# A change to a kernel

A Trainium2 kernel in Tile. Each change is traced through the code before it is run; then its result is given, and at the end why.

## The inputs

From the reference program:

~~~python
D_MODEL = 1024
BATCH = 1
SEQ = 1024
DEPTH = 1
MLA_HEADS = 8
MLA_Q_RANK = 384
MLA_KV_RANK = 256
MLA_NOPE = 64
MLA_ROPE = 32
MLA_V = 64
MLA_WIDTH = MLA_HEADS * MLA_V
ROPE_THETA = 10000.0
Q_BLOCK = 128
GLA_HEADS = 4
GLA_HEAD_K = 64
GLA_HEAD_V = 128
GLA_DK = GLA_HEADS * GLA_HEAD_K
GLA_DV = GLA_HEADS * GLA_HEAD_V
GLA_GATE_RANK = 16
GLA_GATE_NORMALIZER = 16.0
GLA_CHUNK = 64
PLE_DIM = 256
EPS = 1e-6
IN_SPLITS = (
    MLA_Q_RANK,
    MLA_KV_RANK,
    MLA_ROPE,
    MLA_WIDTH,
    GLA_DK,
    GLA_DK,
    GLA_DV,
    GLA_GATE_RANK,
    GLA_DV,
    D_MODEL,
    D_MODEL,
)
IN_WIDTH = sum(IN_SPLITS)
kernel_name = 'hybrid_mla_gla_gated_merge_ple'
_drawn_inputs = setup_inputs
def setup_inputs(seed: int = 0) -> dict:
    key = jax.random.key(seed)
    ks = jax.random.split(key, 24)
    f32 = jnp.float32
    def w(k, shape, fan_in):
        return jax.random.normal(k, shape, f32) * (fan_in ** -0.5)
    def gain(k, shape):
        return 1.0 + 0.02 * jax.random.normal(k, shape, f32)
    x = jax.random.normal(ks[0], (BATCH, SEQ, D_MODEL), f32)
    p = jax.random.normal(ks[1], (DEPTH, BATCH, SEQ, PLE_DIM), f32)
    offs = jax.random.randint(ks[2], (BATCH, 1), 0, 4096, dtype=jnp.int32)
    positions = offs + jnp.arange(SEQ, dtype=jnp.int32)[None, :]
    return {
        'x': x,
        'p': p,
        'positions': positions,
        'norm_in_g': gain(ks[3], (DEPTH, D_MODEL)),
        'w_in': w(ks[4], (DEPTH, D_MODEL, IN_WIDTH), D_MODEL),
        'q_norm_g': gain(ks[5], (DEPTH, MLA_Q_RANK)),
        'w_uq': w(ks[6], (DEPTH, MLA_Q_RANK, MLA_HEADS * (MLA_NOPE + MLA_ROPE)), MLA_Q_RANK),
        'kv_norm_g': gain(ks[7], (DEPTH, MLA_KV_RANK)),
        'w_ukv': w(ks[8], (DEPTH, MLA_KV_RANK, MLA_HEADS * (MLA_NOPE + MLA_V)), MLA_KV_RANK),
        'w_gk_up': w(ks[9], (DEPTH, GLA_GATE_RANK, GLA_DK), GLA_GATE_RANK),
        'b_gk': 0.1 * jax.random.normal(ks[10], (DEPTH, GLA_DK), f32),
        'gla_norm_g': gain(ks[11], (DEPTH, GLA_HEAD_V)),
        'w_mla_br': w(ks[12], (DEPTH, MLA_WIDTH, D_MODEL), MLA_WIDTH),
        'w_gla_br': w(ks[13], (DEPTH, GLA_DV, D_MODEL), GLA_DV),
        'w_out': w(ks[14], (DEPTH, D_MODEL, D_MODEL), D_MODEL),
        'w_ple': w(ks[15], (DEPTH, PLE_DIM, D_MODEL), PLE_DIM),
        'ple_norm_g': gain(ks[16], (DEPTH, D_MODEL)),
        'ple_gate_norm_g': gain(ks[17], (DEPTH, D_MODEL)),
        'w_ple_gate': w(ks[18], (DEPTH, D_MODEL, D_MODEL), D_MODEL),
        'final_norm_g': gain(ks[19], (D_MODEL,)),
    }
def setup_inputs(seed=0):
    import zlib
    import numpy as np
    out = dict(_drawn_inputs(seed))
    spreads = {}
    factors = {'norm_in_g': 4.885,
     'q_norm_g': 8.0,
     'kv_norm_g': 8.0,
     'b_gk': 4.464,
     'gla_norm_g': 29.001,
     'ple_norm_g': 50.168,
     'ple_gate_norm_g': 64.0,
     'final_norm_g': 8.024}
    for name, (base, spread) in spreads.items():
        noise = np.random.default_rng([zlib.crc32(name.encode()), seed]).standard_normal(out[name].shape)
        drawn = base * np.exp(spread * noise) if base else spread * noise
        out[name] = __import__('jax').numpy.asarray(drawn.astype(out[name].dtype))
    for name, factor in factors.items():
        out[name] = (out[name] * factor).astype(out[name].dtype)
    return out
~~~

## The kernel

This version passes the check below. Parts that the changes do not touch are left out, as marked.

~~~python
import math
import numpy as np
import concourse.bass as bass
import concourse.tile as tile
from concourse import mybir
F32 = mybir.dt.float32
F32R = mybir.dt.float32r
I32 = mybir.dt.int32
AF = mybir.ActivationFunctionType
ALU = mybir.AluOpType
PSUM = bass.MemoryType.PSUM
DRAM = bass.MemoryType.DRAM
P = 128
S = 1024
D = 1024
HALF = 512
EPS = 1e-6
HEADS = 8
SCALE = (64 + 32) ** -0.5
NSLOT = 35
NMORE = 4
NTMP = 6
NG = 6
V_IN, V_Q, V_KV, V_BGK, V_GLA, V_PLE, V_PG, V_FIN = 0, 8, 11, 13, 15, 16, 24, 32
NVEC = 40
C_ID, C_GM, C_CM, C_RST, C_FREQ, C_SGN = 0, 128, 256, 1280, 1792, 1793
NCST = 1795
MAGIC = 12582912.0
TWO_PI = 2.0 * math.pi
def _pieces(v):
    a = np.float64(v)
    out = []
    for _ in range(2):
        m, e = math.frexp(a)
        p = math.ldexp(round(math.ldexp(m, 12)), e - 12)
        out.append(p)
        a = a - p
    out.append(float(np.float32(a)))
    return out
def hybrid_kernel(tc, a, out):
    nc = tc.nc
    from contextlib import ExitStack
    with ExitStack() as ctx:
        sp = ctx.enter_context(tc.tile_pool(name="slots", bufs=1))
        cp = ctx.enter_context(tc.tile_pool(name="cst", bufs=1))
        tp = ctx.enter_context(tc.tile_pool(name="tmp", bufs=NTMP))
        sm = ctx.enter_context(tc.tile_pool(name="small", bufs=4))
        dr = ctx.enter_context(tc.tile_pool(name="scratch", bufs=1, space=DRAM))
# ... lines 49 to 52 left out
        def uid(name):
            count[0] += 1
            return f"{name}_{count[0]}"
        def alloc(dt=F32, name="t"):
            i = free.pop(0)
            t = pools[i >= NSLOT].tile([P, S], dt, tag=f"s{i}", name=uid(name))
            held[id(t)] = (i, t)
            return t
        def drop(*ts):
            for t in ts:
                if id(t) in held:
                    i, _ = held.pop(id(t))
                    free.append(i)
        def big(dt, name):
            return sp.tile([P, 8 * S], dt, tag="big", name=name)
        def t2(name, dt=F32):
            return tp.tile([P, HALF], dt, tag="t2", name=uid(name))
        def small(name, w, dt=F32, bufs=4):
            return sm.tile([P, w], dt, tag=f"{name}{w}", name=uid(name), bufs=bufs)
        def f(t):
            return t.bitcast(F32)
        def hs(h):
            return slice(h * HALF, (h + 1) * HALF)
        ident = cp.tile([P, P], F32, name="ident")
        ones = cp.tile([P, P], F32, name="ones")
        wm0 = cp.tile([P, NVEC + 128], F32, name="wm0")
        vec = wm0[:, 0:NVEC]
        fs = cp.tile([P, 3], F32, name="fs")
        rx = cp.tile([P, 8], F32, name="rx")
        nc.gpsimd.memset(ones, 1.0)
        ones_r = cp.tile([P, P], F32R, name="ones_r")
        nc.scalar.activation(ones_r, ones, AF.Copy)
        warm = cp.tile([P, 1], F32, name="warm")
        nc.scalar.activation(warm, ones[:, 0:1], AF.Exp)
        def col(c):
            return vec[:, c : c + 1]
        def psum_pool(tags, ps):
            def get(tag, name="ps"):
                w, bufs = tags[tag]
                return ps.tile([P, w], F32, tag=tag, name=uid(name), bufs=bufs)
            return get
        def split(dst_hi, dst_lo, src, eng=None):
            nc.scalar.activation(dst_hi, src, AF.Copy)
            (eng or nc.vector).tensor_tensor(dst_lo, src, f(dst_hi), op=ALU.subtract)
        def split_gain(dst_hi, dst_lo, src, g):
            nc.scalar.activation(dst_hi, src, AF.Copy, scale=g)
            nc.vector.scalar_tensor_tensor(dst_lo, src, g, f(dst_hi), op0=ALU.mult, op1=ALU.subtract)
        def load_w(src, w, eng=None):
            raw = alloc(F32, "wr")
            nc.sync.dma_start(raw[:, :w], src)
            hi = alloc(F32R, "wh")
            lo = hi[:, HALF:S] if w <= HALF else alloc(F32R, "wl")
            split(hi[:, :w], lo[:, :w], raw[:, :w], eng)
            drop(raw)
            return hi, lo
        def mm3(ps, lh, ll, rh, rl, first, last):
            nc.tensor.matmul(ps, lh, rh, start=first, stop=False)
            nc.tensor.matmul(ps, lh, rl, start=False, stop=False)
            nc.tensor.matmul(ps, ll, rh, start=False, stop=last)
        def bank(get, hi, lo, w, c0, kts, xh, xl, h, evict, tag="d"):
            ps = get(tag, "d")
            n = len(kts)
            for i, kt in enumerate(kts):
                c = slice(c0 + kt * w, c0 + kt * w + w)
                mm3(ps[:w], hi[:, c], lo[:, c], xh[kt][:, hs(h)], xl[kt][:, hs(h)], i == 0, i == n - 1)
            evict(h, ps)
        def stream(get, jobs, xh, xl, primed=None, ahead=1, order=None):
            order = order or [(n, h) for n in range(len(jobs)) for h in range(2)]
            ws, todo = {}, list(dict.fromkeys(n for n, _ in order))
            if primed:
                ws[todo.pop(0)] = primed
            def fetch():
                if todo:
                    n = todo.pop(0)
                    ws[n] = load_w(jobs[n][0], jobs[n][1] * jobs[n][2])
            while len(ws) < ahead:
                fetch()
            yield
            left = dict.fromkeys(range(len(jobs)), 2)
            for n, h in order:
                src, w, nk, evict = jobs[n]
                if left[n] == 2:
                    fetch()
                bank(get, *ws[n], w, 0, range(nk), xh, xl, h, evict)
                left[n] -= 1
                if not left[n]:
                    drop(*ws.pop(n))
                yield
        def newton(dst, ss, n, w):
            v = small("nv", w)
            nc.vector.tensor_scalar(v, ss, 1.0 / n, EPS, op0=ALU.mult, op1=ALU.add)
            yi = small("ny", w, I32)
            nc.vector.tensor_scalar(yi, v.bitcast(I32), 1, None, op0=ALU.logical_shift_right)
            nc.vector.tensor_scalar(yi, yi, -1, 1597463007, op0=ALU.mult, op1=ALU.add)
            y = yi.bitcast(F32)
            for it in range(3):
                t = small("nt", w)
                nc.vector.tensor_tensor(t, y, y, op=ALU.mult)
                nc.vector.scalar_tensor_tensor(t, t, -0.5, v, op0=ALU.mult, op1=ALU.mult)
                o = dst if it == 2 else small("nz", w)
                nc.vector.scalar_tensor_tensor(o, t, 1.5, y, op0=ALU.add, op1=ALU.mult)
                y = o
        def newton1(dst, s1, s2, n):
            v = small("mv", 1)
            nc.vector.tensor_scalar(v, s1, s2, 0.5 / n, op0=ALU.add, op1=ALU.mult)
            yi = small("my", 1, I32)
            nc.vector.tensor_scalar(yi, v.bitcast(I32), 1, None, op0=ALU.logical_shift_right)
            nc.vector.tensor_scalar(yi, yi, -1, 1593268703 - 2**31, op0=ALU.mult, op1=ALU.add)
            y = yi.bitcast(F32)
            for it in range(3):
                t = small("mt", 1)
                nc.vector.tensor_scalar(t, y, y, v, op0=ALU.mult, op1=ALU.mult)
                o = dst if it == 2 else small("mz", 1)
                nc.vector.tensor_scalar(o, t, 1.5, y, op0=ALU.subtract, op1=ALU.mult)
                y = o
        def rstd_rows(get, tag, acc, n, r):
            pr = get(tag, "ss")
            for tb in range(8):
                nc.tensor.matmul(pr[:, tb : tb + 1], acc[:, tb * P : (tb + 1) * P], ones[:, 0:1], start=True, stop=True)
            newton(r, pr[:, :8], n, 8)
        def rstd_parts(r):
            rh, rl = small("rh", 8, F32R, bufs=2), small("rl", 8, bufs=2)
            nc.scalar.activation(rh, r, AF.Copy)
            nc.vector.tensor_tensor(rl, r, f(rh), op=ALU.subtract)
            return f(rh), rl
        def rstd_bcast(get, tag, parts, h):
            pb = get(tag, "rb")[:, :HALF]
            for i, r in enumerate(parts):
                dg = t2("dg", F32R)
                nc.vector.tensor_tensor(
                    dg.rearrange("p (t c) -> p t c", c=P),
                    ident.unsqueeze(1).to_broadcast([P, 4, P]),
                    r[:, 4 * h : 4 * h + 4].unsqueeze(2).to_broadcast([P, 4, P]),
                    op=ALU.mult,
                )
                nc.tensor.matmul(pb, ones_r, dg, start=i == 0, stop=i == 1)
            return pb
        d_e = [dr.tile([P, S], F32, name=f"d_e{m}") for m in range(8)]
        d_gm = [dr.tile([P, S], F32, name=f"d_gm{m}") for m in range(4)]
        d_ta = [dr.tile([P, S], F32, name=f"d_ta{m}") for m in range(8)]
        d_tb = [dr.tile([P, S], F32, name=f"d_tb{m}") for m in range(8)]
        d_rc = [dr.tile([1, HALF], F32, name=f"d_rc{n}") for n in range(16)]
        d_rq = [[dr.tile([P, S], F32, name=f"d_rq{g}{y}") for y in range(2)] for g in range(2)]
        d_zb = [dr.tile([P, S], F32, name=f"d_zb{m}") for m in range(8)]
        W_GQ, W_GK, W_GG, W_GM, W_MA, W_CQ, W_CKV, W_MB = 0, 2, 4, 8, 12, 20, 23, 25
        def job(i, evict):
            return (a["w_in"][i * P : (i + 1) * P, :], P, 8, evict)
# ... lines 200 to 203 left out
        gk = [gqkv[:, (2 + t) * S : (3 + t) * S] for t in range(2)]
        def vtok(tb):
            return gqkv[:, 4 * S + tb * HALF : 4 * S + (tb + 1) * HALF]
        with tc.tile_pool(name="ps0", bufs=1, space=PSUM) as ps0:
            get = psum_pool({"d": (HALF, 6), "u": (HALF, 2)}, ps0)
            def ev_misc(h, ps):
                nc.vector.tensor_tensor(kr[:, hs(h)], ps, rb[:, hs(h)], op=ALU.mult)
            def ev_q(t):
                def ev(h, ps):
                    nc.vector.scalar_tensor_tensor(gq[t][:, hs(h)], ps, 0.125, rb[:, hs(h)], op0=ALU.mult, op1=ALU.mult)
                return ev
            def ev_k(t):
                def ev(h, ps):
                    nc.vector.tensor_tensor(gk[t][:, hs(h)], ps, rb[:, hs(h)], op=ALU.mult)
                return ev
# ... lines 219 to 221 left out
            for _ in range(4):
                nc.tensor.matmul(pw.rearrange("p (t c) -> p t c", c=P), ones_r, ones_r.unsqueeze(1).to_broadcast([P, 4, P]), start=True, stop=True)
            nc.sync.dma_start(wm0, a["w_misc"][:, 0 : NVEC + 128])
            xh, xl, xT = [], [], []
            acc = [alloc(F32, "xacc"), alloc(F32, "xacc")]
            first = stream(get, jobs, xh, xl)
            for k in range(8):
                t = alloc(F32, "xT")
                if k == 0:
# ... lines 231 to 235 left out
                    split(w0[0][:, 0:128], w0[1][:, 0:128], wm0[:, NVEC : NVEC + 128])
                else:
                    nc.sync.dma_start(t, a["xT"][k * P : (k + 1) * P, :])
                xh.append(alloc(F32R, f"xh{k}"))
                xl.append(alloc(F32R, f"xl{k}"))
                if k == 0:
# ... lines 242 to 244 left out
                    drop(wr)
                else:
                    split_gain(xh[k], xl[k], t, col(V_IN + k))
                xT.append(t)
# ... lines 249 to 252 left out
            for k in range(8):
                if k < 2:
                    nc.scalar.activation(acc[k], xT[k], AF.Square)
                else:
                    nc.scalar.activation(xT[k], xT[k], AF.Square)
                    eng = nc.gpsimd if k % 2 == 0 else nc.vector
                    eng.tensor_tensor(acc[k % 2], acc[k % 2], xT[k], op=ALU.add)
            nc.vector.tensor_tensor(acc[0], acc[0], acc[1], op=ALU.add)
            drop(*xT)
            rstd_rows(get, "u", acc[0], D, rx)
            drop(*acc)
            parts = rstd_parts(rx)
            for h in range(2):
                pb = rstd_bcast(get, "u", parts, h)
                nc.scalar.activation(rb[:, hs(h)], pb, AF.Copy)
            for h in range(2):
                bank(get, *w0, P, 0, range(8), xh, xl, h, ev_misc)
            drop(*w0)
            for _ in first:
# ... lines 272 to 279 left out
            split(up_h, up_l, up)
            for r, part in enumerate((up_h, up_l, up_h, up_l)):
                nc.sync.dma_start(f(wgk[16 * r : 16 * r + 16]), f(part[16 * r : 16 * r + 16]))
            gci = alloc(I32, "gci")
            nc.sync.dma_start(gci[:, :HALF], a["cmask"])
            gm16 = f(gci[:, HALF : HALF + P])
            nc.sync.dma_start(gm16, a["cst"][:, C_GM : C_GM + P])
            glow = alloc(F32R, "glow")
            nc.scalar.activation(glow[64:128], kr[64:128], AF.Copy)
            nc.vector.tensor_tensor(glow[96:128], kr[96:128], f(glow[96:128]), op=ALU.subtract)
            bt = [alloc(F32, f"b{t}") for t in range(2)]
            order = [(h, t) for h in range(2) for t in range(2)]
            ms = {}
            for h, t in order:
                pz = get("u", "z")
                e_, ms[h, t] = bt[t][:, hs(h)], t2("zm")
                nc.tensor.matmul(pz, wgk[:, t * P : (t + 1) * P], glow[64:128, hs(h)], start=True, stop=True)
                nc.scalar.activation(e_, pz, AF.Abs, bias=col(V_BGK + t))
                nc.vector.tensor_scalar(ms[h, t], pz, col(V_BGK + t), 0.0, op0=ALU.add, op1=ALU.min)
            for t in range(2):
                nc.scalar.activation(bt[t], bt[t], AF.Exp, scale=-1.0)
            for t in range(2):
                nc.scalar.activation(bt[t], bt[t], AF.Ln, bias=1.0)
            for h, t in order:
                m_ = ms[h, t]
                nc.vector.tensor_tensor(m_, m_, bt[t][:, hs(h)], op=ALU.subtract)
                nc.vector.tensor_tensor_scan(bt[t][:, hs(h)], rst, m_, 0.0, op0=ALU.mult, op1=ALU.add)
            drop(glow, gcst, wg)
            cs = [alloc(F32, "cs") for _ in range(2)]
            def rope_tables():
                nc.sync.dma_start(fs, a["cst"][:, C_FREQ : C_FREQ + 3])
# ... lines 311 to 314 left out
                drop(posi)
                nc.vector.tensor_scalar(ang, ang, fs[:, 0:1], None, op0=ALU.mult)
                kk = alloc(F32, "kk")
                for step in (2048.0, 1.0):
                    yield
                    nc.vector.tensor_scalar(kk, ang, 1.0 / (TWO_PI * step), MAGIC, op0=ALU.mult, op1=ALU.add)
                    nc.vector.tensor_scalar(kk, kk, MAGIC, None, op0=ALU.subtract)
                    for c in _pieces(TWO_PI * step):
                        yield
                        nc.vector.scalar_tensor_tensor(ang, kk, -c, ang, op0=ALU.mult, op1=ALU.add)
                pi_f = 3.1415925
                nc.vector.tensor_scalar(ang, ang, pi_f, -pi_f, op0=ALU.min, op1=ALU.max)
                nc.scalar.activation(cs[0], ang, AF.Sin, scale=0.5)
                nc.scalar.activation(cs[1], ang, AF.Sin, scale=fs[:, 1:2])
                nc.scalar.activation(kk[32:64], ang[32:64], AF.Sin, scale=fs[32:64, 2:3])
                nc.vector.tensor_tensor(cs[0], cs[0], cs[0], op=ALU.mult)
                yield
                nc.vector.tensor_scalar(cs[0], cs[0], -2.0, 1.0, op0=ALU.mult, op1=ALU.add)
                nc.vector.tensor_tensor(kr[0:32], kr[0:32], cs[0][0:32], op=ALU.mult)
                nc.vector.tensor_tensor(kk[0:32], kr[32:64], kk[32:64], op=ALU.mult)
                yield
                nc.vector.tensor_tensor(kr[0:32], kr[0:32], kk[0:32], op=ALU.add)
                split(krt[0:32], krt[32:64], kr[0:32])
                nc.scalar.activation(krt[64:96], f(krt[0:32]), AF.Copy, scale=0.5)
                nc.scalar.activation(krt[96:128], f(krt[32:64]), AF.Copy, scale=0.5)
                drop(ang, kk, kr)
                yield
            krt = alloc(F32R, "krt")
            rope = rope_tables()
            wv += [load_w(a["w_gv"][:, j * S : (j + 1) * S], S) for j in range(2, 4)]
            for tb in range(8):
                ps = get("d", "gv")
                for kt in range(8):
                    hi, lo = wv[kt // 2]
                    c = slice((kt % 2) * HALF, (kt % 2 + 1) * HALF)
                    xs = slice(tb * P, (tb + 1) * P)
                    mm3(ps, xh[kt][:, xs], xl[kt][:, xs], hi[:, c], lo[:, c], kt == 0, kt == 7)
                nc.scalar.activation(vtok(tb), ps, AF.Copy, scale=rx[:, tb : tb + 1])
                for _ in range(2):
                    next(rope, None)
            for hi, lo in wv:
                drop(hi, lo)
        with tc.tile_pool(name="psG", bufs=1, space=PSUM) as psG:
            gctx = ExitStack()
            gp = gctx.enter_context(tc.tile_pool(name="gtmp", bufs=NG))
            get = psum_pool({"d": (HALF, 2), "L": (S, 2), "o": (HALF, 1), "u": (HALF, 1)}, psG)
            def g2(name, dt=F32):
                return gp.tile([P, HALF], dt, tag="g2", name=uid(name))
            def state_tile(t):
                return gp.tile([P, P], F32, tag=f"st{t}", name=uid("st"), bufs=6)
            sg = [alloc(F32, f"sg{m}") for m in range(4)]
            def scaled(h, ps):
                z = t2("z")
                nc.vector.tensor_tensor(z, ps, rb[:, hs(h)], op=ALU.mult)
                return z
            def halved(h, ps):
                z = t2("z")
                nc.vector.scalar_tensor_tensor(z, ps, 0.5, rb[:, hs(h)], op0=ALU.mult, op1=ALU.mult)
                return z
            def ev_gg(m):
                def ev(h, ps):
                    z, th = halved(h, ps), t2("th")
                    nc.scalar.activation(th, z, AF.Tanh)
                    nc.vector.scalar_tensor_tensor(sg[m][:, hs(h)], th, 1.0, z, op0=ALU.add, op1=ALU.mult)
                return ev
            def ev_gm(m):
                def ev(h, ps):
                    z, th = halved(h, ps), t2("th")
                    nc.scalar.activation(th, z, AF.Tanh)
                    nc.vector.scalar_tensor_tensor(z, th, 1.0, z, op0=ALU.add, op1=ALU.mult)
                    nc.sync.dma_start(d_gm[m][:, hs(h)], z)
                return ev
            def ev_t(dst):
                def ev(h, ps):
                    z = scaled(h, ps)
                    nc.scalar.activation(z, z, AF.Tanh, scale=0.5)
                    nc.sync.dma_start(dst[:, hs(h)], z)
                return ev
            lat, lat_big = {}, []
            def ev_c(nm, n):
                lat[nm] = ([None] * n, [None])
                def of(j):
                    def ev(h, ps):
                        raw, acc_ = lat[nm]
                        if not lat_big:
                            lat_big.append(big(F32, "latents"))
                        if h == 0:
                            o0 = 0 if nm == "ckv" else 3
                            acc_[0] = lat_big[0][:, o0 * S : (o0 + 1) * S]
                            raw[j] = lat_big[0][:, (o0 + 1 + j) * S : (o0 + 2 + j) * S]
                        x = raw[j][:, hs(h)]
                        nc.vector.tensor_tensor(x, ps, rb[:, hs(h)], op=ALU.mult)
                        if j == 0:
                            nc.scalar.activation(acc_[0][:, hs(h)], x, AF.Square)
                        else:
                            sq = t2("csq")
                            nc.scalar.activation(sq, x, AF.Square)
                            nc.gpsimd.tensor_tensor(acc_[0][:, hs(h)], acc_[0][:, hs(h)], sq, op=ALU.add)
                    return ev
                return of
            ev_ckv, ev_cq = ev_c("ckv", 2), ev_c("cq", 3)
            state = [None, None]
            def gla(t, h):
                q, k, b = gq[t][:, hs(h)], gk[t][:, hs(h)], bt[t][:, hs(h)]
                def level(B):
                    n = HALF // (2 * B)
                    def v(x):
                        return x.rearrange("p (n two b) -> p n two b", two=2, b=B)
# ... lines 423 to 431 left out
                    return r_
                def rows(hd):
                    return slice(64 * hd, 64 * hd + 64)
                def cross(L, lt, rt):
                    for c in range(4):
                        for hd in range(2):
                            cs = slice(c * P, (c + 1) * P)
                            nc.tensor.matmul(
                                L[:, hd * HALF + c * P : hd * HALF + (c + 1) * P],
                                lt[rows(hd), cs],
                                rt[rows(hd), cs],
                                start=True,
                                stop=True,
                            )
                kd = g2("kd")
# ... lines 447 to 454 left out
                for c in range(4):
                    nc.tensor.transpose(pk[:, c * P : (c + 1) * P], kd[:, c * P : (c + 1) * P], ident)
                kdT = g2("kdT")
                nc.scalar.activation(kdT, pk, AF.Copy)
                pu = get("u", "U")
                for c in range(4):
                    tb = 4 * h + c
                    for hd in range(2):
                        e0 = (2 * t + hd) * P
                        nc.tensor.matmul(
                            pu[rows(hd), c * P : (c + 1) * P],
                            kdT[:, c * P + 64 * hd : c * P + 64 * hd + 64],
                            vtok(tb)[:, e0 : e0 + P],
                            start=True,
                            stop=True,
                        )
                states = []
                for c in range(4):
                    states.append(state[t])
                    s_ = state_tile(t)
                    if state[t] is None:
                        nc.vector.tensor_copy(s_, pu[:, c * P : (c + 1) * P])
                    else:
                        nc.vector.scalar_tensor_tensor(
                            s_, state[t], dec[:, c : c + 1], pu[:, c * P : (c + 1) * P], op0=ALU.mult, op1=ALU.add
                        )
                    state[t] = s_
                qe = g2("qe")
                nc.scalar.activation(qe, b, AF.Exp, scale=1.0 / 16.0)
                nc.vector.tensor_tensor(qe, qe, q, op=ALU.mult)
                yield
                at = alloc(F32, "at")
                L = get("L", "L16")
                r16 = level(16)
# ... lines 489 to 491 left out
                for c in range(4):
                    for hd in range(2):
                        o0, i0 = hd * HALF + c * P, c * P
                        nc.tensor.matmul(
                            L[0:64, o0 + 64 : o0 + 128], r64[rows(hd), i0 : i0 + 64], r64[rows(hd), i0 + 64 : i0 + 128], start=True, stop=True
                        )
                yield
                r32 = level(32)
                for hd in range(2):
                    for c in range(4):
                        for j in (0, 64):
                            o0, i0 = hd * HALF + c * P + j, c * P + j
                            nc.tensor.matmul(
                                L[j : j + 32, o0 + 32 : o0 + 64],
                                r32[rows(hd), i0 : i0 + 32],
                                r32[rows(hd), i0 + 32 : i0 + 64],
                                start=True,
                                stop=True,
                                tile_position=(64 * hd, j),
                            )
                at8 = at.rearrange("p (c n) -> p c n", c=8)
                nc.vector.tensor_tensor(at8, L.rearrange("p (c n) -> p c n", c=8), gm16.unsqueeze(1).to_broadcast([P, 8, P]), op=ALU.mult)
                yield
                def put(L, i):
                    nc.vector.copy_predicated(
                        at8,
                        gci[:, i * P : (i + 1) * P].unsqueeze(1).to_broadcast([P, 8, P]),
                        L.rearrange("p (c n) -> p c n", c=8),
                    )
                for i, B in enumerate((8, 4, 2)):
                    r_ = level(B)
                    L = get("L", f"L{B}")
                    cross(L, r_, r_)
                    put(L, i)
                    yield
                dd, rq, rk = g2("dd"), g2("rq"), g2("rk")
                def v2(x):
                    return x.rearrange("p (n two) -> p n two", two=2)
                d0 = dd[:, 0:256]
                nc.vector.tensor_tensor(d0, v2(b)[:, :, 1], v2(b)[:, :, 0], op=ALU.subtract)
                nc.vector.tensor_scalar(d0, d0, -1280.0, None, op0=ALU.max)
                nc.scalar.activation(dd[:, 256:512], d0, AF.Exp, scale=-1.0 / 16.0)
                nc.scalar.activation(d0, d0, AF.Exp, scale=1.0 / 16.0)
                nc.gpsimd.tensor_copy(v2(rq)[:, :, 0], v2(q)[:, :, 0])
                nc.gpsimd.tensor_copy(v2(rk)[:, :, 0], v2(k)[:, :, 0])
                nc.vector.tensor_tensor(v2(rq)[:, :, 1], v2(q)[:, :, 1], d0, op=ALU.mult)
                nc.vector.tensor_tensor(v2(rk)[:, :, 1], v2(k)[:, :, 1], dd[:, 256:512], op=ALU.mult)
                L = get("L", "L1")
                cross(L, rk, rq)
                put(L, 3)
                yield
                ss = small("gss", 8)
                oss = []
                prev = None
                for hd in range(2):
                    po = get("o", "o")
                    e0 = (2 * t + hd) * P
                    for c in range(4):
                        tb = 4 * h + c
                        cs = slice(c * P, (c + 1) * P)
                        st = states[c]
                        i1 = nc.tensor.matmul(
                            po[:, cs],
                            at[:, hd * HALF + c * P : hd * HALF + (c + 1) * P],
                            vtok(tb)[:, e0 : e0 + P],
                            start=True,
                            stop=st is None,
                        )
                        if c:
                            tc.add_manual_dep(
                                i1.ins,
                                prev.ins.name,
                                mybir.DependencyInfo(mybir.DependencyClass.NoSync, mybir.DependencyReason.DATA),
                                reason="one group at a time in a bank",
                            )
                        prev = i1
                        if st is not None:
                            prev = nc.tensor.matmul(po[:, cs], qe[rows(hd), cs], st[rows(hd), :], start=False, stop=True)
                    os_ = g2("os")
                    nc.scalar.activation(os_, po, AF.Copy)
                    junk = t2("junk")
                    for c in range(4):
                        cs = slice(c * P, (c + 1) * P)
                        nc.scalar.activation(junk[:, cs], os_[:, cs], AF.Square, accum_out=ss[:, hd * 4 + c : hd * 4 + c + 1])
                    oss.append(os_)
                drop(at)
                yield
                rs = small("grs", 8)
                newton(rs, ss, 128, 8)
                yield
                for hd in range(2):
                    m = 2 * t + hd
                    os_ = oss[hd]
                    o4 = os_.rearrange("p (c n) -> p c n", c=4)
                    nc.gpsimd.tensor_tensor(o4, o4, rs[:, hd * 4 : hd * 4 + 4].unsqueeze(2).to_broadcast([P, 4, P]), op=ALU.mult)
                    pt = get("u", "oT")
                    for c in range(4):
                        nc.tensor.transpose(pt[:, c * P : (c + 1) * P], os_[:, c * P : (c + 1) * P], ident)
                    nc.vector.scalar_tensor_tensor(sg[m][:, hs(h)], pt, col(V_GLA), sg[m][:, hs(h)], op0=ALU.mult, op1=ALU.mult)
                yield
            jobs = [job(W_GG + m, ev_gg(m)) for m in range(4)]
            jobs += [job(W_GM + m, ev_gm(m)) for m in range(4)]
            jobs += [job(W_MA + m, ev_t(d_ta[m])) for m in range(8)]
            jobs += [job(W_MB + m, ev_t(d_tb[m])) for m in range(8)]
            jobs += [job(W_CKV + j, ev_ckv(j)) for j in range(2)]
            jobs += [job(W_CQ + j, ev_cq(j)) for j in range(3)]
            fill = stream(get, jobs, xh, xl)
            next(fill)
            def steps():
                for h in range(2):
                    for t in range(2):
                        yield from gla(t, h)
            next(fill)
            n_left = 2 * len(jobs) - 5
            for _ in steps():
                next(fill)
                n_left -= 1
            drop(*bt, gci)
            gctx.close()
            pools[1] = ctx.enter_context(tc.tile_pool(name="slots2", bufs=1))
            free.extend(range(NSLOT, NSLOT + NMORE))
            oh, ol = [], []
            for m in range(4):
                oh.append(alloc(F32R, "oh"))
                ol.append(alloc(F32R, "ol"))
                split(oh[m], ol[m], sg[m])
                drop(sg[m])
                next(fill)
            def finish_latent(get, t1_, t2_, nm, nfeat, gcol):
                raw, (acc_,) = lat[nm]
                n = len(raw)
                ch = [alloc(F32R, "ch") for _ in range(n)]
                cl = [alloc(F32R, "cl") for _ in range(n)]
                r = small("rstd", 8)
                rstd_rows(get, t1_, acc_, nfeat, r)
                parts = rstd_parts(r)
                for h in range(2):
                    pb = rstd_bcast(get, t2_, parts, h)
                    for j in range(n):
                        xs = raw[j][:, hs(h)]
                        nc.vector.scalar_tensor_tensor(xs, xs, col(gcol + j), pb, op0=ALU.mult, op1=ALU.mult)
                        split(ch[j][:, hs(h)], cl[j][:, hs(h)], xs)
                return ch, cl
            getB = []
            def ev_yb(m):
                def ev(h, ps):
                    tb_ = t2("tb")
                    nc.sync.dma_start(tb_, d_tb[m][:, hs(h)])
                    nc.vector.scalar_tensor_tensor(tb_, tb_, 1.0, ps, op0=ALU.add, op1=ALU.mult)
                    nc.sync.dma_start(d_zb[m][:, hs(h)], tb_)
                return ev
            yb = stream(lambda *x: getB[0](*x), [(a["w_gla_br"][m * P : (m + 1) * P, :], P, 4, ev_yb(m)) for m in range(8)], oh, ol)
            for n in range(n_left - 5):
                next(fill)
            kvh, kvl = finish_latent(get, "o", "L", "ckv", 256, V_KV)
            next(fill)
            next(fill)
            next(fill)
            next(yb)
            for _ in fill:
                pass
            drop(*xh, *xl, rb)
        with tc.tile_pool(name="psB", bufs=1, space=PSUM) as psB:
            get = psum_pool({"d": (HALF, 4), "S": (HALF, 3), "o": (HALF, 1)}, psB)
            getB.append(get)
            cmask = alloc(F32, "cm")
            nc.sync.dma_start(cmask, a["cst"][:, C_CM : C_CM + S])
            wv_ = load_w(a["w_v"], S)
            for _ in range(2):
                next(yb)
            qh, ql = finish_latent(get, "o", "S", "cq", 384, V_Q)
            for _ in range(4):
                next(yb)
            qk = {}
            def rope_queries(g):
                hi, lo = load_w(a["w_qr"][g * P : (g + 1) * P, :], 384)
                def ev(h, ps):
                    t1, t_ = t2("rt"), t2("rt")
                    nc.vector.tensor_tensor(t1, ps, cs[0][:, hs(h)], op=ALU.mult)
                    nc.vector.tensor_tensor(t_[0:64], ps[64:128], cs[1][64:128, hs(h)], op=ALU.mult)
                    nc.vector.tensor_tensor(t_[64:128], ps[0:64], cs[1][0:64, hs(h)], op=ALU.mult)
                    nc.gpsimd.tensor_tensor(t1, t1, t_, op=ALU.add)
                    rh, rl = t2("rh", F32R), t2("rl", F32R)
                    split(rh, rl, t1)
                    for y, r_ in enumerate((rh, rl)):
                        nc.sync.dma_start(d_rq[g][y][:, hs(h)], f(r_))
                for h in range(2):
                    bank(get, hi, lo, P, 0, range(3), qh, ql, h, ev)
                    yield
                drop(hi, lo)
            def make_pair(pr):
                hi, lo = load_w(a["w_qk"][pr * P : (pr + 1) * P, :], 640)
                yield
                for nm in ("qh", "ql", "kh", "kl"):
                    for hn in (2 * pr, 2 * pr + 1):
                        qk[nm, hn] = alloc(F32R, nm)
                for y, nm in enumerate(("kh", "kl")):
                    nc.sync.dma_start(f(qk[nm, 2 * pr][64:96]), f(krt[32 * y : 32 * y + 32]))
                for y, nm in enumerate(("qh", "ql")):
                    d_ = d_rq[pr // 2][y].rearrange("(s h r) c -> h s r c", s=2, h=4)[2 * pr % 4]
                    for s_ in range(2):
                        nc.sync.dma_start(f(qk[nm, 2 * pr][64 + 16 * s_ : 80 + 16 * s_]), d_[s_])
                def ev(x):
                    def ev_(h, ps):
                        split(qk[x + "h", 2 * pr + 1][:, hs(h)], qk[x + "l", 2 * pr + 1][:, hs(h)], ps)
                    return ev_
                for x, c0, n, xh_, xl_ in (("q", 0, 3, qh, ql), ("k", 384, 2, kvh, kvl)):
                    for h in range(2):
                        bank(get, hi, lo, P, c0, range(n), xh_, xl_, h, ev(x))
                        yield
                    for y in range(2):
# ... lines 703 to 705 left out
                        for r in (0, 32):
                            if x == "k":
                                nc.sync.dma_start(t1[r : r + 32], f(krt[64 + 32 * y : 96 + 32 * y]))
                            else:
                                d_ = d_rq[pr // 2][y].rearrange("(s h r) c -> h s r c", s=2, h=4)[2 * pr % 4 + 1]
                                for s_ in range(2):
# ... lines 712 to 714 left out
            for tb in range(8):
                ps = get("d", "v")
                hi, lo = wv_
                for kt in range(2):
                    c = slice(kt * HALF, (kt + 1) * HALF)
                    xs = slice(tb * P, (tb + 1) * P)
                    mm3(ps, kvh[kt][:, xs], kvl[kt][:, xs], hi[:, c], lo[:, c], kt == 0, kt == 1)
                v4 = vp[:, tb * S : (tb + 1) * S].rearrange("p (n two e) -> p n two e", two=2, e=64)
                split(v4[:, :, 0, :], v4[:, :, 1, :], ps.rearrange("p (n e) -> p n e", e=64))
# ... lines 724 to 729 left out
            def scores(hn, hf, res):
                if hf:
                    sl = [alloc(F32, "p") for _ in range(4)]
                    views = sl
                else:
                    sl = [alloc(F32, "p") for _ in range(2)]
                    views = [sl[0][:, 896:1024], sl[1][:, 0:256], sl[0][:, 512:896], sl[0][:, 0:512]]
                den4 = small("den", 4)
                qh_, ql_, kh_, kl_ = (qk[n, hn][0 : 128 if hn % 2 else 96] for n in ("qh", "ql", "kh", "kl"))
                for qb in range(4 * hf, 4 * hf + 4):
                    w = (qb + 1) * P
                    qs = slice(qb * P, (qb + 1) * P)
                    den = den4[:, qb - 4 * hf : qb - 4 * hf + 1]
                    pt = views[qb - 4 * hf]
                    nm = 3.0e38
                    for c0 in range(0, w, HALF):
                        c = slice(c0, min(w, c0 + HALF))
                        cw = c.stop - c0
                        st = get("S", "s")[:, :cw]
                        mm3(st, qh_[:, qs], ql_[:, qs], kh_[:, c], kl_[:, c], True, True)
                        low, nm = nm, small("nm", 1)
                        nc.vector.tensor_tensor_reduce(
                            out=pt[:, c],
                            in0=st,
                            in1=cmask[:, S - cw : S] if c.stop == w else cmask[:, 0:cw],
                            scale=-SCALE,
                            scalar=low,
                            op0=ALU.add,
                            op1=ALU.min,
                            accum_out=nm,
# ... lines 760 to 767 left out
            def weighted(hn, hf, pq, sl, rc4):
                pr, odd = divmod(hn, 2)
                r = slice(64 * odd, 64 * odd + 64)
                ro = slice(64 - 64 * odd, 128 - 64 * odd)
                prc = get("d", "rcT")
                nc.tensor.transpose(prc[0:4, 0:P], rc4, ident)
                rr = small("rr", P, bufs=2)
                nc.vector.tensor_copy(rr[0:4], prc[0:4, 0:P])
# ... lines 776 to 780 left out
                nc.gpsimd.tensor_tensor(gt[r], gt[r], rB[r], op=ALU.mult)
                po = get("o", "o")
                nk = 4 * hf + 4
                late_ = []
                def product(kb, n0, ts_):
                    vv = vp[:, kb * S + hn * P : kb * S + (hn + 1) * P]
                    nc.tensor.matmul(po[:, n0:], vv, ts_[:, n0:HALF], start=kb == 0, stop=False)
                    nc.tensor.matmul(po[:, n0:], vv, ts_[:, HALF + n0 : S], start=False, stop=kb == nk - 1)
                    drop(ts_)
                for kb in range(nk):
# ... lines 791 to 793 left out
                    for j in range(j0, 4):
                        nc.tensor.transpose(pt[:, j * P : (j + 1) * P], pq[j][:, kb * P : (kb + 1) * P], ident)
                    ts_ = alloc(F32R, "pt")
                    th, tl = ts_[:, 0:HALF], ts_[:, HALF:S]
# ... lines 798 to 803 left out
                drop(*sl)
                if og[pr] is None:
                    og[pr] = alloc(F32, "og")
                oo = og[pr][r, hs(hf)]
                nc.scalar.activation(oo, po[ro], AF.Copy)
                nc.vector.tensor_tensor(oo, po[r], oo, op=ALU.add)
                nc.gpsimd.tensor_tensor(oo, oo, gt[r], op=ALU.mult)
                yield
            mh, ml = [], []
            getC, ooh, ool = [], [], []
            def ev_ya(m):
                def ev(h, ps):
                    if h == 0:
                        mh.append(alloc(F32R, "mh"))
                        ml.append(alloc(F32R, "ml"))
                    ta, zb = t2("ta"), t2("zb")
                    nc.sync.dma_start(ta, d_ta[m][:, hs(h)])
                    nc.sync.dma_start(zb, d_zb[m][:, hs(h)])
                    nc.vector.scalar_tensor_tensor(ta, ta, 1.0, ps, op0=ALU.add, op1=ALU.mult)
                    nc.vector.tensor_tensor(ta, ta, zb, op=ALU.add)
                    split(mh[m][:, hs(h)], ml[m][:, hs(h)], ta)
                return ev
# ... lines 826 to 829 left out
            def parts(pr, h):
                if len(ooh) == pr:
                    ooh.append(alloc(F32R, "oh"))
                    ool.append(alloc(F32R, "ol"))
                split(ooh[pr][:, hs(h)], ool[pr][:, hs(h)], og[pr][:, hs(h)])
                if h:
                    drop(og[pr])
            re_ = cp.tile([P, 8], F32, name="re")
            def embed():
# ... lines 839 to 847 left out
                for tb in range(8):
                    xs = slice(tb * P, (tb + 1) * P)
                    for c in range(2):
                        ps = get("d", "e")
                        for kt in range(2):
                            mm3(ps, pe[kt][0][:, xs], pe[kt][1][:, xs], we[kt][0][:, hs(c)], we[kt][1][:, hs(c)], kt == 0, kt == 1)
                        er, junk = t2("er"), t2("junk")
                        nc.scalar.activation(er, ps, AF.Copy)
                        nc.scalar.activation(junk, er, AF.Square, accum_out=s2[:, 2 * tb + c : 2 * tb + c + 1])
                        nc.gpsimd.tensor_tensor(er, er, gb[:, hs(c)], op=ALU.mult)
                        nc.sync.dma_start(d_e[tb][:, hs(c)], er)
                        yield
                s1 = small("es", 8)
                nc.vector.tensor_reduce(s1, s2.rearrange("p (t c) -> p t c", c=2), axis=mybir.AxisListType.X, op=ALU.add)
                newton(re_, s1, D, 8)
                nc.vector.tensor_scalar(re_, re_, 0.5, None, op0=ALU.mult)
# ... lines 864 to 866 left out
            def pump():
                if side and next(side[0], 0) == 0:
                    if side.pop(0) is yb:
                        drop(*oh, *ol)
# ... lines 871 to 922 left out
        with tc.tile_pool(name="psC", bufs=1, space=PSUM) as psC:
# ... lines 924 to 932 left out
            def ev_x2(m):
                def ev(h, ps):
                    if h == 0:
                        gh.append(alloc(F32R, "gh"))
                        gl.append(alloc(F32R, "gl"))
                    xs = t2("xr")
                    nc.sync.dma_start(xs, a["xT"][m * P : (m + 1) * P, hs(h)])
                    nc.vector.scalar_tensor_tensor(xs, ps, 0.5, xs, op0=ALU.mult, op1=ALU.add)
                    split_gain(gh[m][:, hs(h)], gl[m][:, hs(h)], xs, col(V_PG + m))
                    late.append((m, h, xs))
                return ev
            def turn():
                m, h, xs = late.pop(0)
                pt = get("t", "xt")
                for j in range(4):
                    nc.tensor.transpose(pt[:, j * P : (j + 1) * P], xs[:, j * P : (j + 1) * P], ident)
                nc.scalar.activation(x2m[:, 4 * h : 4 * h + 4, m * P : (m + 1) * P], pt.rearrange("p (t c) -> p t c", t=4), AF.Copy)
            late = []
            def load_pg(b):
                src, n = (a["w_pgA"][b * P : (b + 1) * P], 2) if b < 2 else (a["w_pgB"], 4)
                return [load_w(src[:, j * S : (j + 1) * S], S) for j in range(n)]
# ... lines 954 to 965 left out
            dn = cp.tile([P, 1], F32, name="dn")
# ... lines 967 to 975 left out
            s3 = cp.tile([P, 32], F32, name="s3")
            QW = 256
# ... lines 978 to 1024 left out
def _tiles(w, cols, width=P):
    K = w.shape[0]
    n = len(cols) // width
    w = w[:, np.asarray(cols)].reshape(K // P, P, n, width)
    return np.ascontiguousarray(w.transpose(2, 1, 0, 3).reshape(n * P, K // P * width))
# ... lines 1030 to 1033 left out
    def lvl(B):
        return (j // (2 * B) == i // (2 * B)) & (j % (2 * B) < B) & (i % (2 * B) >= B)
# ... lines 1036 to 1040 left out
    rows = np.arange(P)
# ... lines 1042 to 1049 left out
def _layout(inputs):
# ... lines 1051 to 1058 left out
    cq, ckv, kr, gm, gq, gk, gv, gl, gg, ma, mb = seg
# ... lines 1060 to 1065 left out
    for pr in range(4):
        A, B = 2 * pr, 2 * pr + 1
# ... lines 1068 to 1071 left out
    rows = [np.arange(h * 96 + 64 + s, h * 96 + 80 + s) for g4 in (0, 4) for s in (0, 16) for h in range(g4, g4 + 4)]
# ... lines 1073 to 1083 left out
    o["w_gk_up"] = np.ascontiguousarray(np.tile(g["w_gk_up"][0], (4, 1)))
# ... lines 1085 to 1089 left out
def kernel(**inputs):
# ... lines 1091 to 1094 left out
    aps = {
        n: nc.dram_tensor(f"in_{n}", v.shape, mybir.dt.from_np(v.dtype), kind="ExternalInput").ap() for n, v in arrays.items()
    }
    out = nc.dram_tensor("out_0", (S, D), F32, kind="ExternalOutput").ap()
# ... lines 1099 to 1104 left out
~~~

## The check

Each version is built for the chip and then run in the instruction-level simulator with its race detector on. The run must end, and the outputs must be finite and agree with the reference within bounds. A version can fail by a data race, a semaphore race, a deadlock, NaN or inf, wrong values, a read of memory that it has not written, or a refusal by the build. The simulator fills memory that was never written with NaN and refuses most reads of bytes that still belong to an earlier tile. Tile gives a tile its slot at its first write; tiles of one tag take their slots in the order in which the code first writes them, while other ready work may be reordered; a deadlock over slots is found when the kernel is built.

## Change 1, to the kernel above

~~~diff
--- before.py
+++ after.py
@@ -357,7 +357,7 @@
         with tc.tile_pool(name="psG", bufs=1, space=PSUM) as psG:
             gctx = ExitStack()
             gp = gctx.enter_context(tc.tile_pool(name="gtmp", bufs=NG))
-            get = psum_pool({"d": (HALF, 2), "L": (S, 2), "o": (HALF, 1), "u": (HALF, 1)}, psG)
+            get = psum_pool({"d": (HALF, 3), "L": (S, 2), "u": (HALF, 1)}, psG)
             def g2(name, dt=F32):
                 return gp.tile([P, HALF], dt, tag="g2", name=uid(name))
             def state_tile(t):
@@ -542,33 +542,31 @@
                 yield
                 ss = small("gss", 8)
                 oss = []
-                prev = None
+                po = [get("L", "o") for _ in range(2)]
+                prev = {}
+                for c in range(4):
+                    tb = 4 * h + c
+                    cs = slice(c * P, (c + 1) * P)
+                    st = states[c]
+                    for part in range(2 if st is None else 3):
+                        for hd in range(2):
+                            k2 = hd ^ (part == 1)
+                            r, hc = rows(k2), slice(hd * HALF + c * P, hd * HALF + (c + 1) * P)
+                            e0 = (2 * t + hd) * P
+                            lt, rt = (at[r, hc], vtok(tb)[r, e0 : e0 + P]) if part < 2 else (qe[r, cs], st[r, :])
+                            i1 = nc.tensor.matmul(po[k2][:, hc], lt, rt, start=part < 2, stop=part == 2 or st is None or k2 != hd)
+                            if (k2, hd) in prev:
+                                tc.add_manual_dep(
+                                    i1.ins,
+                                    prev[k2, hd].ins.name,
+                                    mybir.DependencyInfo(mybir.DependencyClass.NoSync, mybir.DependencyReason.DATA),
+                                    reason="one group at a time in a bank",
+                                )
+                            prev[k2, hd] = i1
                 for hd in range(2):
-                    po = get("o", "o")
-                    e0 = (2 * t + hd) * P
-                    for c in range(4):
-                        tb = 4 * h + c
-                        cs = slice(c * P, (c + 1) * P)
-                        st = states[c]
-                        i1 = nc.tensor.matmul(
-                            po[:, cs],
-                            at[:, hd * HALF + c * P : hd * HALF + (c + 1) * P],
-                            vtok(tb)[:, e0 : e0 + P],
-                            start=True,
-                            stop=st is None,
-                        )
-                        if c:
-                            tc.add_manual_dep(
-                                i1.ins,
-                                prev.ins.name,
-                                mybir.DependencyInfo(mybir.DependencyClass.NoSync, mybir.DependencyReason.DATA),
-                                reason="one group at a time in a bank",
-                            )
-                        prev = i1
-                        if st is not None:
-                            prev = nc.tensor.matmul(po[:, cs], qe[rows(hd), cs], st[rows(hd), :], start=False, stop=True)
                     os_ = g2("os")
-                    nc.scalar.activation(os_, po, AF.Copy)
+                    nc.scalar.activation(os_, po[0][:, hs(hd)], AF.Copy)
+                    nc.vector.tensor_tensor(os_, po[1][:, hs(hd)], os_, op=ALU.add)
                     junk = t2("junk")
                     for c in range(4):
                         cs = slice(c * P, (c + 1) * P)
@@ -643,7 +641,7 @@
             yb = stream(lambda *x: getB[0](*x), [(a["w_gla_br"][m * P : (m + 1) * P, :], P, 4, ev_yb(m)) for m in range(8)], oh, ol)
             for n in range(n_left - 5):
                 next(fill)
-            kvh, kvl = finish_latent(get, "o", "L", "ckv", 256, V_KV)
+            kvh, kvl = finish_latent(get, "u", "L", "ckv", 256, V_KV)
             next(fill)
             next(fill)
             next(fill)
~~~

### Trace

1. The hunks, in order.
- Hunk 1: the `psG` PSUM pool loses tag "o" (HALF, 1) and tag "d" goes from 2 to 3 slots.
- Hunk 2: the GLA output stage takes two tiles `po` of tag "L" ([128, 1024] fp32, two banks each). The K=128 product `at`·`vtok` becomes two K=64 products over `rows(0)` and `rows(1)`. The `qe`·`st` product stays as part 2. Manual edges are keyed by `(k2, hd)`. The evacuation becomes a ScalarE copy of `po[0]` plus a new VectorE add of `po[1]`.
- Hunk 3: `finish_latent` for "ckv" takes tag "u" in place of "o" for `rstd_rows`.

2. PSUM space. A bank holds 512 fp32 per partition. "d": 3 × 1 bank, "L": 2 × 2 banks, "u": 1 bank. The sum is 3 + 4 + 1 = 8 banks, or 16 KiB, the whole partition; before it was 2 + 4 + 1 + 1 = 8. Is "o" still asked for in `psG`? The printed uses were `get("o", "o")` in `gla` and the "ckv" call, and both are changed. The later "o" uses belong to the `psB` table, which still has the tag.

3. The matmul loop by hand, t=0, h=0. At c=0, `states[0]` is None, so there are two parts.
- part 0, hd 0: k2=0, rows 0:64, `po[0][:, 0:128]`, start, stop.
- part 0, hd 1: k2=1, rows 64:128, `po[1][:, 512:640]`, start, stop.
- part 1, hd 0: k2 = 0 ^ True = 1, rows 64:128, `po[1][:, 0:128]`.
- part 1, hd 1: k2=0, rows 0:64, `po[0][:, 512:640]`.

At c=1, tb=1, `st` is set.
- part 0 writes `po[0][:, 128:256]` and `po[1][:, 640:768]` with start=True, stop=False.
- part 1 writes `po[1][:, 128:256]` and `po[0][:, 640:768]` with start and stop.
- part 2 has k2=hd and adds `qe[rows(hd), 128:256]`·`st[rows(hd), :]` onto the part 0 regions, with start=False and stop=True.

The last trip, t=1, h=1, c=3, has tb=7. It writes columns 384:512 and 896:1024, and e0 is 256 or 384, so `vtok` columns end at 512, the width of `vtok`.

4. Values. Before, head hd received the sum over 128 keys of `at[k, hc]`·`v[k, e]` plus the state term. Now `po[0][:, hs(hd)]` holds keys 0..63 and `po[1][:, hs(hd)]` holds keys 64..127. The state term sits in `po[hd]` once. In part 2, r = `rows(hd)`, the same rows as the old `qe[rows(hd), cs]` and `st[rows(hd), :]`. The add restores the old sum, up to fp32 rounding order. Are all columns written before they are read? Four chunks × two heads × 128 columns cover 1024 columns of each tile on 128 partitions, because each `lt` has 128 columns. Nothing left from an earlier L tile is read.

5. Does one group's start clear another group's bits? The Trainium skill, page "PSUM — Partial Sum Buffer", states that a first matmul clears the written-bits of its whole bank on the quadrants it writes, and that a later matmul without the flag then overwrites. Each (tile, half) is one bank, keyed `(k2, hd)`.
- Bank (0,0) sees part 0 then part 2 for each c. Bank (1,1) sees the same.
- Banks (1,0) and (0,1) see only part 1, single matmuls with start and stop.
- Part 1 runs between part 0 and part 2, but it writes the other bank of each tile, which the clear does not reach.
- The start of c+1 in bank (0,0) must follow part 2 of c. `prev[k2, hd] = i1` is updated after each matmul, so part 0 of c+1 gets an edge to part 2 of c.

That start clears bits and leaves the data, so finished columns stay readable.

6. Row tiles sharing a bank. The same page warns that two TensorE writes from different row tiles of one tiling mode into one bank × quadrant collide if nothing orders them. Every write to `po[k2]` takes operands from `rows(k2)`: parts 0 and 1 by `r = rows(k2)`, and part 2 with k2=hd. So `po[0]` is written only from row tile 0 and `po[1]` only from row tile 64, and two live tiles hold disjoint banks. The Trainium skill, page "TensorE: Matmul & The Clock Gate", states that matmuls start and end in program order, and that the tile position follows the operands' start partitions. `lt` and `rt` both start at partition 0 or both at 64, and the output starts at partition 0, which are legal positions. A slot's earlier tenant was written by `cross` from other rows. The slot passes to `po` only after `put` has read that tile, and `put` follows those writes.

7. Slots of tag "L" and deadlock. The order of first writes is L16, L8, L4, L2, L1, `po[0]`, `po[1]`, with two slots.
- `po[0]` needs L2's slot, which is free after `put(L, 2)`.
- `po[1]` needs L1's slot, which is free after `put(L, 3)`.
- Neither `put` depends on `po`. The part 0 matmuls read `at`, so they wait for the last `put` in any case.
- Both `po` tiles are released after the two copies and the two adds.

Do those readers wait on an L slot? They need `os_` from "g2" (6 slots). The order of g2 first writes is unchanged: `qe` is last read by part 2, before the copies, and `rq` and `rk` by `cross`. The first `os_` can now be written only after all matmuls of both heads, which need no g2 slot. The second `os_` needs a second free slot, and both were already live together in `oss`. The bodies of `level` and lines 447–454 and 489–491 are left out, so their tile counts are not traced. In the code the next `gla` writes L16 after its state stage; that write waits for the `po` release, which depends on nothing later in the code.

8. The new add. `os_` is written by `nc.scalar.activation(os_, po[0][:, hs(hd)], AF.Copy)` and then read and rewritten by VectorE. The add has one PSUM input and one SBUF input, both at partition 0, which respects the limit of one PSUM tensor input. Can ScalarE and VectorE meet in one bank? ScalarE reads only `po[0]` and VectorE only `po[1]`. All matmuls into a bank come before its read in the code, and Tile orders writer before reader per bank. The `Square` into `junk` and the later GpSimd multiply on `os_` now follow the add through the tile's own dependency. The removed block held only the old NoSync edges, and step 5 shows their replacements.

9. Hunk 3. `rstd_rows(get, "u", ...)` takes a [128, 512] tile and writes `pr[:, 0:8]`, the same shape as "o". The previous "u" tile is the last `oT`, released by the `sg` update of `gla(1, 1)`, which `steps()` has already traced. `newton` reads `pr[:, :8]` once. `rstd_bcast` then uses "L", whose last `po` tiles were released in the same `gla`. The third "d" slot only allows more overlap.

10. Weighing. No fault was found in the printed lines. The riskiest access is part 2 accumulating with start=False after part 1 has started groups in the same tile. It closes because `k2 = hd ^ (part == 1)` sends part 1 to the other bank and `prev[k2, hd]` orders each bank. The remaining risk is a slot cycle through the unseen lines. The forecast is a pass.

Verdict before the run: it passes the check (chance of passing: 85 in 100).

### Result

The version passed the check. It also gave the right result on a Trainium2 chip.

## Why change 1 passed

A near version failed with a data race:

~~~text
PsumBankConflict: PSUM bank conflict (core 0): PE WRITE(o_186_1345) and the earlier PE WRITE(o_186_1345) both use PSUM bank 0, partitions 0-31, and nothing orders them: the earlier instruction is PE instruction #745 and engine PE is only synchronized with PE instructions through #720. PSUM collision: two Tensor Engine matmuls from different row tiles (stationary operands at SBUF partitions 0 and 64, tiling mode 64x128) write the same PSUM bank quadrant (partitions 0-127 and 0-127) without ordering. The PE array runs different row tiles of one tiling mode concurrently; on trn2 this is NRT error 1004 (PSUM_COLLISION) at 4 or more fp32 columns per matmul and silently wrong sums at 1-2 columns.
[cut]
~~~

From that version to this one:

~~~diff
--- before.py
+++ after.py
@@ -543,6 +543,6 @@
                 ss = small("gss", 8)
                 oss = []
-                po = get("L", "o")
-                prev = [None, None]
+                po = [get("L", "o") for _ in range(2)]
+                prev = {}
                 for c in range(4):
                     tb = 4 * h + c
@@ -551,23 +551,21 @@
                     for part in range(2 if st is None else 3):
                         for hd in range(2):
-                            o = po[:, hd * HALF + c * P : hd * HALF + (c + 1) * P]
+                            k2 = hd ^ (part == 1)
+                            r, hc = rows(k2), slice(hd * HALF + c * P, hd * HALF + (c + 1) * P)
                             e0 = (2 * t + hd) * P
-                            r = rows(hd ^ (part == 1))
-                            if part < 2:
-                                lt, rt = at[r, hd * HALF + c * P : hd * HALF + (c + 1) * P], vtok(tb)[r, e0 : e0 + P]
-                            else:
-                                lt, rt = qe[r, cs], st[r, :]
-                            i1 = nc.tensor.matmul(o, lt, rt, start=part == 0, stop=part == (1 if st is None else 2))
-                            if prev[hd]:
+                            lt, rt = (at[r, hc], vtok(tb)[r, e0 : e0 + P]) if part < 2 else (qe[r, cs], st[r, :])
+                            i1 = nc.tensor.matmul(po[k2][:, hc], lt, rt, start=part < 2, stop=part == 2 or st is None or k2 != hd)
+                            if (k2, hd) in prev:
                                 tc.add_manual_dep(
                                     i1.ins,
-                                    prev[hd].ins.name,
+                                    prev[k2, hd].ins.name,
                                     mybir.DependencyInfo(mybir.DependencyClass.NoSync, mybir.DependencyReason.DATA),
                                     reason="one group at a time in a bank",
                                 )
-                            prev[hd] = i1
+                            prev[k2, hd] = i1
                 for hd in range(2):
                     os_ = g2("os")
-                    nc.scalar.activation(os_, po[:, hs(hd)], AF.Copy)
+                    nc.scalar.activation(os_, po[0][:, hs(hd)], AF.Copy)
+                    nc.vector.tensor_tensor(os_, po[1][:, hs(hd)], os_, op=ALU.add)
                     junk = t2("junk")
                     for c in range(4):
~~~

The risk lies in splitting the `at`·`vtok` product into two K=64 matmuls, with operands at SBUF partitions 0 and 64. These are two row tiles. The Trainium skill, page "PSUM — Partial Sum Buffer", states that writes from different row tiles of one tiling mode into one bank and quadrant collide if nothing orders them, and the message says the same.

The near version took one tile, `po = get("L", "o")`, with `r = rows(hd ^ (part == 1))`. Each head's bank received both row tiles: head 0's bank got part 0 from partition 0, then part 1 from partition 64. The message names one tile, `o_186_1345`, on both sides and partitions 0 and 64. That is likely parts 0 and 1 of one head; the pair is not named. Its NoSync edge on `prev[hd]` did not count as ordering, since such an edge only fixes the issue order.

This version writes `po[k2][:, hc]` with `r = rows(k2)`, so each of the two tiles sees one row tile, in all three parts. `start=part < 2` opens part 1 in its own bank, and the VectorE add of `po[1][:, hs(hd)]` joins the halves. The NoSync edges remain and keep one group at a time in a bank, with part 2 ahead of the next chunk's start. The chip run agreed.

The trace in hindsight. The forecast was right. Step 6 decided it: every write to `po[k2]` takes operands from `rows(k2)`, which is the property the near version lacked. Step 5 closed the written-bits risk through the `(k2, hd)` edges.

Two sentences of the trace were too strong, though neither touches the verdict. Step 7 says that the first `os_` waits for all matmuls of both heads. Its copy reads only `po[0][:, hs(0)]`, a bank that only parts 0 and 2 of head 0 write, so nothing printed makes it wait for the last matmul of head 1. Step 8 says that the removed block held only the old NoSync edges, but it also held the old matmuls and the old `po` tile; the NoSync edges were only its manual orderings.

Step 7 rested on left-out lines: the "g2" tile counts of `level` and the L16 matmuls were not traced. Step 6 named only `cross` as the earlier writer of a slot, which holds for L2 and L1, the tenants that `po[0]` and `po[1]` follow; its words "from other rows" fit only one of the two banks of each tile, since `cross` writes head 0's half from `rows(0)` and head 1's half from `rows(1)`. The successful build and run settle the doubt about a slot cycle that steps 7 and 10 left open.

To carry over. When a K=128 matmul is split into products over different partition ranges of its operands, list for each PSUM bank which start partitions write it. Where two row tiles of one tiling mode would write one bank and quadrant, give each row tile a bank of its own, as the separate PSUM tiles do here, or order the writes; a NoSync edge does not keep those writes apart.
